# A change to a kernel

A Trainium2 kernel in raw Bass. Each change is traced through the code before it is run; then its result is given, and at the end why.

## The inputs

From the reference program:

~~~python
D_MODEL = 1024
BATCH = 1
SEQ = 256
DEPTH = 2
DEC_BATCH = 8
DEC_SEQ = 1
PAST_LEN = 2048
PAGE_SIZE = 128
N_AB_LAYERS = (DEPTH + 1) // 2
N_C_LAYERS = DEPTH // 2
CHUNK = 64
GLA_HEADS = 4
GLA_DK = D_MODEL // 2 // GLA_HEADS
GLA_DV = D_MODEL // GLA_HEADS
GLA_KEY = GLA_HEADS * GLA_DK
GLA_VAL = GLA_HEADS * GLA_DV
GLA_RANK = 16
GLA_NORMALIZER = 16.0
SSD_INNER = D_MODEL
SSD_HEADDIM = 64
SSD_HEADS = SSD_INNER // SSD_HEADDIM
SSD_STATE = 128
SSD_GROUPS = 2
SSD_CONV = 4
SSD_CONV_DIM = SSD_INNER + 2 * SSD_GROUPS * SSD_STATE
HG_EXPAND = 128
HG_HEADS = D_MODEL // HG_EXPAND
HG_F = HG_HEADS * HG_EXPAND
HG_I = D_MODEL
HG_DI = HG_I // HG_HEADS
N_EXPERTS = 16
N_GROUPS = 4
EXPERTS_PER_GROUP = N_EXPERTS // N_GROUPS
TOP_K = 2
D_FF_EXPERT = 512
ALPHA = (2 * DEPTH) ** 0.25
BETA = (8 * DEPTH) ** -0.25
EPS = 1e-5
AB_SPLITS = (GLA_KEY, GLA_KEY, GLA_VAL, GLA_VAL, GLA_RANK, SSD_INNER, SSD_CONV_DIM, SSD_HEADS)
AB_IN = sum(AB_SPLITS)
C_IN = sum(C_SPLITS)
~~~

The reference program's inputs, by name, type and shape:

~~~text
x_prompt: float32 [1, 256, 1024]
x_sample: float32 [8, 1, 1024]
state_gla: float32 [1, 8, 4, 128, 256]
state_ssd: float32 [1, 8, 16, 128, 64]
state_conv: float32 [1, 8, 3, 1536]
state_hgrn: float32 [1, 8, 8, 128, 128]
w_in_ab: float32 [1, 1024, 5664]
w_gk2: float32 [1, 16, 512]
b_gk2: float32 [1, 512]
gla_norm_w: float32 [1, 256]
conv_w: float32 [1, 4, 1536]
conv_b: float32 [1, 1536]
dt_bias: float32 [1, 16]
a_log: float32 [1, 16]
d_skip: float32 [1, 16]
ssd_norm_w: float32 [1, 1024]
w_out_ab: float32 [1, 2048, 1024]
w_in_c: float32 [1, 1024, 4096]
lower_bounds: float32 [2, 1024]
hg_norm_w: float32 [1, 128]
w_out_c: float32 [1, 1024, 1024]
router_w: float32 [1024, 16]
router_bias: float32 [16]
w_gate: float32 [2, 16, 1024, 512]
w_up: float32 [2, 16, 1024, 512]
w_down: float32 [2, 16, 512, 1024]
ln1_w: float32 [2, 1024]
ln1_b: float32 [2, 1024]
ln2_w: float32 [2, 1024]
ln2_b: float32 [2, 1024]
~~~

## The kernel

This version passes the check below. Parts that the changes do not touch are left out, as marked.

~~~python
from contextlib import ExitStack
import concourse.bass as bass
from concourse import mybir
F32 = mybir.dt.float32
ALU = mybir.AluOpType
ACT = mybir.ActivationFunctionType
AX = mybir.AxisListType.X
P = 128
D = 1024
DC = D // P
NP = 256
NB = 8
T = NP + NB
DEPTH = 2
ALPHA = (2 * DEPTH) ** 0.25
EPS = 1e-5
C = 64
NC = NP // C
# ... lines 19 to 29 left out
NORM_GLA, NORM_SSD, NORM_HG = 256, 512, 128
# ... lines 31 to 42 left out
Q0, K0, VV0, G0, Z0, XS0, B0, C0 = 0, 4, 8, 16, 24, 32, 40, 42
# ... lines 44 to 51 left out
AB_AHEAD, AB_GLA, AB_SSD = 6, 8, 32
HEAD_FEED = (4, 4, 4, 5, 4, 4, 4, 4, 4, 4, 4, 3)
HEAD_POINTS = (sum(HEAD_FEED[:4]), sum(HEAD_FEED[:7]), sum(HEAD_FEED))
AB_POINTS = [AB_GLA] + [(DC * AB_GLA + HEAD_POINTS[2] * h + at) // DC for h in range(4) for at in HEAD_POINTS]
# ... lines 56 to 63 left out
def trunk_program(nc, ins, outs):
# ... lines 65 to 67 left out
    with ExitStack() as ctx:
        def sb(name, shape, dt=F32):
            return ctx.enter_context(nc.sbuf_tensor(name, shape, dt))
        sems = {}
        def sem(name):
            if name not in sems:
                sems[name] = ctx.enter_context(nc.semaphore(name))
            return sems[name]
        bank = [ctx.enter_context(nc.psum_tensor(f"bank{i}", [P, 512], F32)) for i in range(8)]
        ring = sb("ring", [P, SLOTS, SLOT_W])
        xT = sb("xT", [P, DC, T])
        A = sb("A", [P, AB_CHUNKS, T])
        W = sb("W", [P, 10880])
        ident = sb("ident", [P, P])
        ones = sb("ones", [P, P])
# ... lines 83 to 102 left out
        eps_col = sb("eps_col", [P, 1])
        def area(base, *shape):
            n = 1
            for s in shape:
                n *= s
            assert base + n <= W.shape[1]
            v = W[:, base:base + n]
            if len(shape) == 2:
                v = v.rearrange("p (a b) -> p a b", a=shape[0])
            if len(shape) == 3:
                v = v.rearrange("p (a b c) -> p a b c", a=shape[0], b=shape[1])
            return v
# ... lines 115 to 123 left out
        AB_IN0, GLA_ST0, SSD_ST0, AB_OUT0, MOE0 = 0, 11, 13, 15, 19
# ... lines 125 to 139 left out
        C_IN0 = MOE0 + MOE_SLOTS
# ... lines 141 to 143 left out
        MOE1 = C_OUT0 + 2
        def c_in(g):
            return (C_IN0 if g < 4 else C_IN4 - 4) + g
        PLACE = [0, 1, 0, 1, 0, 1, 0, 1, 0, 1, 0, 2, 3, 4, 5, 2, 3, 1, 0]
# ... lines 148 to 154 stand in the diff
        NTH_HALF = [sum(IN_MOE[m] and PLACE[m] == PLACE[n] for m in range(n + 1)) for n in range(len(PLACE))]
        FILLED = ("first_filled", "slot_filled")
# ... lines 157 to 169 left out
        class Steps:
            def __init__(self, eng, name):
                self.eng, self.sem, self.n = eng, sem(name), 0
            def add(self, ins):
                ins.then_inc(self.sem, 1)
                self.n += 1
            def settle(self):
                self.eng.wait_ge(self.sem, self.n)
            def run(self, ins):
                self.add(ins)
                self.settle()
# ... lines 181 to 208 left out
        def _(sp):
# ... lines 210 to 231 left out
            def fill(n, src):
                if n in EXTRA_FREE:
                    name, value = EXTRA_FREE[n]
                    sp.wait_ge(sem(name), value)
                elif BEFORE[n] >= 0:
                    name, value = last_reader(BEFORE[n])
                    sp.wait_ge(sem(name), value)
                sp.dma_start(place_of(n), src).then_inc(sem(f"slot_filled{PLACE[n]}"), 16)
# ... lines 240 to 303 left out
        gkg = sb("gkg", [P, 4, T])
# ... lines 305 to 317 left out
        hid = area(9856, FF)
# ... lines 319 to 324 left out
        lnm = area(0, T)
        lnr = area(512, T)
        def head_area(h):
            b = 3072 * (h % 2)
            names = {}
            for i, n in enumerate(["G", "E1", "E2", "EL", "EG", "QD"]):
                names[n] = area(b + 256 * i, NP)
            names["ktm"] = area(b + 1536, NC, P)
            names["vtm"] = area(b + 2048, NC, 256)
# ... lines 334 to 340 stand in the diff
            n0, heads = (HG_ST0, 8) if layer else (GLA_ST0, 4)
# ... lines 342 to 349 stand in the diff
        def c_bank(m):
            return bank[1 + 6 * (m % 2)]
        def dec_update(b, dv):
            at = b * dv % 512
            return bank[6][:, at:at + dv]
# ... lines 355 to 358 left out
        def read_turned(layer, J):
            return bank[4][:, 256:256 + J * NB] if layer else bank[2][:, 400:400 + J * NB]
# ... lines 361 to 387 left out
        def _(pool):
# ... lines 389 to 422 left out
            def store_prompt_state(layer, h, dv, dst_p):
                pool.wait_ge(sem("heads_states_ready"), 4 * layer + h + 1)
                pool.dma_start(dst_p[0, 0, h], ST[:, h % 2, NC - 1, 0:dv]).then_inc(
# ... lines 426 to 429 left out
            def gate_head_gla(h):
# ... lines 431 to 435 left out
                st.settle()
                for j in range(2):
# ... lines 438 to 444 stand in the diff
                st.settle()
                pool.sem_inc(sem("heads_gated"), 1)
            def gate_head_hg(h):
# ... lines 448 to 454 stand in the diff
            def gate_z(first, end):
                for c in range(Z0 + first, Z0 + end):
# ... lines 457 to 509 left out
            def norm_adds(k, bcol):
                for i, c in enumerate(NORM_ADDS["pool"]):
# ... lines 512 to 523 left out
                if h in (2, 4, 6):
                    gate_head_hg(h // 2 - 1)
# ... lines 526 to 532 stand in the diff
            stage_end(pool, 6)
            expert_start(1)
# ... lines 535 to 539 left out
        def _(pe):
# ... lines 541 to 576 left out
            def gated_heads(layer, nh, dv, qa, ka, va, v_ready, between, fill):
                H0, J = 4 * layer, dv // P
                per = 512 // dv
                F = NB // per
                F0 = 16 * layer
                def turn_v(h):
                    n = H0 + h
# ... lines 584 to 586 left out
                    for c in range(NC):
                        for j in range(J):
                            tr = pe.transpose(bank[c // per][0:C, (c % per) * dv + j * P:(c % per) * dv + (j + 1) * P],
                                              va(h, j)[:, c * C:(c + 1) * C], ident[:, :])
                    tr.then_inc(sem("heads_v_turned"), 1)
                def scores(h):
                    hb, n = head_area(h), H0 + h
                    pe.wait_ge(sem("heads_prepared"), n + 1)
# ... lines 595 to 601 stand in the diff
                    mm.then_inc(sem("heads_scores_ready"), 1)
                    for c in range(NC):
                        s = slice(c * C, (c + 1) * C)
                        tr = pe.transpose(bank[3][0:C, c * P:(c + 1) * P], hb["EL"][:, s], ident[:, :])
                    tr.then_inc(sem("heads_k_turned"), 1)
                def update(h):
                    hb = head_area(h)
                    pe.wait_ge(sem("heads_kv_copied"), 3 * (H0 + h) + 3)
                    for c in range(NC):
                        mm = pe.matmul(bank[c // per][:, (c % per) * dv:(c % per + 1) * dv], hb["ktm"][0:C, c, :],
                                       hb["vtm"][0:C, c, 0:dv], start=True, stop=True)
                    mm.then_inc(sem("heads_updates_ready"), 1)
                def decode(h, q):
                    for i in quarters(layer, q):
                        if i >= 1:
                            pe.wait_ge(sem("heads_dec_updated"), F0 + F * h + i)
                        for b in range(per * i, per * (i + 1)):
                            for j in range(J):
                                tr = pe.transpose(dec_update(b, dv)[:, j * P:(j + 1) * P],
                                                  va(h, j)[:, NP + b:NP + b + 1].to_broadcast([P, P]), ident[:, :])
                        tr.then_inc(sem("heads_dec_spread"), 1)
                def outputs(h):
                    hb, n = head_area(h), H0 + h
# ... lines 625 to 640 stand in the diff
                    if h + 1 < nh:
                        pe.wait_ge(sem("heads_kv_copied"), 3 * n + 6)
                    for i in range(NB // 4):
                        for q in range(4):
                            b = 4 * i + q
                            mm = pe.matmul(bank[3][32 * q:32 * q + 32, i * dv:(i + 1) * dv],
# ... lines 647 to 666 stand in the diff
                between()
                scores(0)
                update(0)
                for h in range(nh):
                    decode(h, 0)
                    fill(h, 0)
                    if h + 1 < nh:
                        turn_v(h + 1)
                    fill(h, 1)
# ... lines 676 to 682 stand in the diff
                    fill(h, 4)
                    decode(h, 2)
                    fill(h, 5)
                    fill(h, 6)
                    decode(h, 3)
                    fill(h, 7)
                    outputs(h)
                    fill(h, 9)
# ... lines 691 to 699 stand in the diff
                for c in range(NCS):
                    s = slice(c * CS, (c + 1) * CS)
                    pe.transpose(t[:, 16 * c:16 * c + 16], dtT[:, 1, s], ident[0:16, 0:16])
                    pe.transpose(t[:, 32 + 16 * c:48 + 16 * c], dtT[:, 0, s], ident[0:16, 0:16])
                pe.transpose(t[0:NB, 64:80], dtT[:, 0, NP:T], ident[0:16, 0:16])
                for c in range(NCS):
                    pe.matmul(t[:, 80 + 16 * c:96 + 16 * c],
                              dtT[:, 1, (c + 1) * CS - 1:(c + 1) * CS].to_broadcast([16, P]), ident[0:16, 0:16],
                              start=True, stop=True)
                for b in range(NB):
                    mm = pe.matmul(t[:, 112 + 16 * b:128 + 16 * b],
                                   dtT[:, 2, NP + b:NP + b + 1].to_broadcast([16, P]), ident[0:16, 0:16],
# ... lines 712 to 720 left out
            for g in range(2):
# ... lines 722 to 746 left out
                def square_sums(of):
                    pe.wait_ge(sem("ssd_squared"), of + 1)
# ... lines 749 to 819 left out
            def out_part(m, part):
                slot_ready(pe, AB_OUT0 + m // 2)
                w = slot(AB_OUT0 + m // 2, 16)
                for c in part:
                    src = A[:, (VV0 + c) if c < 8 else (XS0 + c - 8), :]
                    if c >= 8:
                        pe.wait_ge(sem("ssd_finished"), c - 7)
                    mm = pe.matmul(out_bank(m)[:, 0:T], w[:, c, (m % 2) * P:(m % 2 + 1) * P], src,
                                   start=(c == 0), stop=(c == 15))
# ... lines 829 to 835 stand in the diff
            out_part(2, gla_half)
            out_part(3, gla_half)
# ... lines 838 to 874 left out
            def experts(n0, layer):
# ... lines 876 to 882 left out
                def turn_tokens(i):
                    b, c0 = i // 2, 4 * (i % 2)
                    for c in range(c0, c0 + 4):
                        tr = pe.transpose(bank[4 + i][:, (c % 4) * P:(c % 4 + 1) * P],
                                          xT[:, c, b * P:(b + 1) * P], ident[:, :])
                    tr.then_inc(sem("xtm_turned"), 1)
# ... lines 889 to 937 left out
                def turn_hidden(p):
                    pe.wait_ge(sem("moe_hidden"), p + 2)
                    for f in range(4):
                        tr = pe.transpose(bank[0][:, f * P:(f + 1) * P], hid[:, f * P:(f + 1) * P], ident[:, :])
                    tr.then_inc(sem("moe_turned"), 1)
# ... lines 943 to 965 left out
                def turn_weights(q0):
                    for q in range(q0, q0 + 4):
# ... lines 968 to 972 left out
                        pe.transpose(bank[4 + q % 4][:, NP:T], WS2[0:NB, 2 * q:2 * q + 2, :].rearrange("p e s -> p (e s)"),
                                     ident[0:NB, 0:NB]).then_inc(sem("pt_turned"), 1)
# ... lines 975 to 1001 left out
                with pe.If(flag > 0):
                    pe.wait_ge(sem("over_gates"), 3 * layer + 1)
                    for b in range(2):
                        tr = pe.transpose(bank[7][0:16, b * P:(b + 1) * P], rt[:, 6, b, :], ident[:, :])
                    tr.then_inc(sem("over_gates"), 1)
# ... lines 1007 to 1078 left out
                project_c(m)
            gated_heads(1, 8, 128, lambda h: A[:, h, :], lambda h: A[:, 32 + h, :], lambda h, j: A[:, VAL0 + h, :],
# ... lines 1081 to 1087 stand in the diff
            experts(MOE1, 1)
            norm_squares(3)
            pe.sem_inc(sem("stage_ended"), 1)
        @block.scalar
        def _(act):
# ... lines 1093 to 1100 left out
            def exps(layer, h):
                hb, n = head_area(h), 4 * layer + h
# ... lines 1103 to 1107 left out
                act.activation(hb["E1"], hb["E1"], ACT.Exp).then_inc(sem("heads_exps"), 1)
                act.wait_ge(sem("heads_exps"), n + 1)
            def small_exp():
                act.wait_ge(sem("small_loaded"), 48)
                act.activation(small[:, 2:3], small[:, 1:2], ACT.Exp).then_inc(sem("a_exp"), 1)
            def bound_tanh():
                act.wait_ge(sem("lb_steps"), 2)
                act.activation(lbc[:, 0, :], lbc[:, 2, :], ACT.Tanh, scale=0.5).then_inc(sem("lb_steps"), 1)
            def gate_logs(out, z, n):
# ... lines 1117 to 1119 left out
                act.activation(out, out, ACT.Ln, bias=1.0).then_inc(sem("gates_ln"), 1)
            def dt_exp():
                act.wait_ge(sem("dt_steps"), 1)
                act.activation(dtT[:, 2, :], dtT[:, 1, :], ACT.Exp).then_inc(sem("dt_steps"), 1)
            def take_ab(m):
                c = AB_ORDER[m]
                act.wait_ge(sem("in0_ready"), m + 1)
                if c in GATED:
                    i = GATED.index(c)
                    if i >= 12:
                        act.wait_ge(sem("z_gated"), i - 11)
                    elif i >= 8:
                        act.wait_ge(sem("heads_gated"), (i - 8) // 2 + 1)
                    act.activation(gate_tanh(c), ab_bank(m)[:, 0:T], ACT.Tanh, scale=0.5).then_inc(sem("in0_tanh"), 1)
                act.copy(A[:, c, :], ab_bank(m)[:, 0:T]).then_inc(sem("in0_copied"), 1)
            def conv_tanh(point):
                for c in CONV_FILLS[point]:
                    i = CONV.index(c)
                    act.wait_ge(sem("conv_done"), i + 1)
                    act.activation(A[:, c, :], conv_acc(c), ACT.Tanh).then_inc(sem("conv_tanh"), 1)
            def fill_ab(h, i):
                for m in range(AB_POINTS[3 * h + i], AB_POINTS[3 * h + i + 1]):
# ... lines 1142 to 1147 stand in the diff
            take_ab(1)
            gate_logs(dtT[:, 1, :], dtT[:, 0, :], 1)
            take_ab(2)
            dt_exp()
            take_ab(3)
            exps(0, 0)
# ... lines 1154 to 1160 stand in the diff
                    hb = head_area(h)
                    act.wait_ge(sem("heads_v_turned"), (H0 + h) + 1)
                    for i in range(NC // per):
                        act.copy(hb["vtm"][0:C, per * i:per * (i + 1), 0:dv],
                                 bank[i][0:C, :].rearrange("p (c v) -> p c v", v=dv)).then_inc(sem("heads_kv_copied"), 1)
                    if per == NC:
                        act.sem_inc(sem("heads_kv_copied"), 1)
                def copy_k(h):
                    hb = head_area(h)
                    act.wait_ge(sem("heads_k_turned"), (H0 + h) + 1)
# ... lines 1171 to 1181 stand in the diff
                            slot_ready(act, (HG_ST0 if layer else GLA_ST0) + i)
                    for b in range(NB):
                        s = decode_state(layer, h, b)
                        mul = act.activation(s, s, ACT.Copy, scale=decx[:, h, b:b + 1])
                    mul.then_inc(sem("heads_decayed"), 1)
                exps(layer, 1)
                st.run(act.activation(decx[:, 0:nh, :], (gkg[:, 0:4, NP:T] if layer == 0 else A[:, 8:16, NP:T]), ACT.Exp))
                copy_v(0)
                between()
                copy_k(0)
                decay_states(0)
                for h in range(nh):
# ... lines 1194 to 1199 stand in the diff
                    if h + 2 < nh:
# ... lines 1201 to 1217 stand in the diff
                st.add(act.copy(s_tm[:, :, :], t[:, 0:64].rearrange("p (a h) -> p a h", h=16)))
                st.add(act.copy(s_dd[0:NB, :], t[0:NB, 64:80]))
                st.add(act.copy(s_el[:, :, :], t[:, 80:112].rearrange("p (a h) -> p a h", h=16)))
                st.add(act.copy(s_egd[:, :, :], t[:, 112:240].rearrange("p (a h) -> p a h", h=16)))
                st.settle()
# ... lines 1223 to 1229 stand in the diff
            st.add(act.activation(s_w[:, :, :], s_w[:, :, :], ACT.Exp))
            st.add(act.activation(s_el[:, :, :], s_el[:, :, :], ACT.Exp))
            st.settle()
            act.sem_inc(sem("w_steps"), 1)
            for g in range(2):
                act.wait_ge(sem("ssd_turned"), g + 1)
                st.add(act.copy(s_bdec[0:NB, :], bank[7][0:NB, 0:P]))
                st.add(act.copy(s_btm[:, :, :], bank[4][:, 256:512].rearrange("p (c k) -> p c k", k=P)))
                st.settle()
                act.sem_inc(sem("ssd_btm_copied"), 1)
                m0 = AB_SSD + 6 * g
# ... lines 1241 to 1248 stand in the diff
                        e = s_E[:, c, 2 * pr:2 * pr + 2, :]
                        st.add(act.activation(e, e, ACT.Exp))
                    if pr in (0, 2):
                        take_ab(m0 + 1 + pr // 2)
                st.settle()
                act.sem_inc(sem("ssd_exps"), 1)
                take_ab(m0 + 3)
                take_ab(m0 + 4)
                act.wait_ge(sem("ssd_update_ready"), 2 * g + 1)
                st.run(act.copy(s_S[:, 0, :], bank[7][:, :]))
                act.sem_inc(sem("ssd_state0"), 1)
                act.wait_ge(sem("eg_steps"), 2 * g + 1)
                st.run(act.copy(s_eg[:, :], bank[5][:, :]))
                act.sem_inc(sem("eg_steps"), 1)
                for i in range(2):
                    act.wait_ge(sem("ssd_reads_ready"), 2 * g + i + 1)
                    act.copy(s_read[:, i, :], bank[5 + 2 * i][:, :]).then_inc(sem("ssd_reads_copied"), 1)
# ... lines 1266 to 1268 left out
                st.run(act.activation(s_sq[:, :, :], A[:, XS0 + 4 * g:XS0 + 4 * g + 4, :], ACT.Square,
                                      scale=NORM_SSD ** -0.5))
# ... lines 1271 to 1276 left out
            def norm_part(k, bcol, after):
                act.preload_act_table_set("natural_log_exp_and_others")
                for c in range(DC):
                    act.wait_ge(sem("norm_centered"), DC * k + c + 1)
                    act.activation(lnsq[:, c, :], xT[:, c, :], ACT.Square, scale=D ** -0.5).then_inc(
# ... lines 1282 to 1284 left out
                act.activation(lnr[:, :], lnr[:, :], ACT.Exp, scale=-0.5).then_inc(sem("norm_roots"), 1)
# ... lines 1286 to 1292 left out
            def experts(layer):
                E0 = E_N * layer
                act.wait_ge(sem("moe_logits"), 3 * layer + 1)
                act.copy(logits4, bank[2][:, 0:T]).then_inc(sem("moe_logits"), 1)
# ... lines 1297 to 1302 left out
                for i in range(4):
                    act.wait_ge(sem("xtm_turned"), 4 * layer + i + 1)
                    act.copy(xtm[:, i // 2, (i % 2) * 512:(i % 2 + 1) * 512], bank[4 + i][:, :]).then_inc(
# ... lines 1306 to 1313 left out
                def turned(p):
                    act.wait_ge(sem("moe_turned"), p + 1)
                    act.copy(hT, bank[0][:, :]).then_inc(sem("hT_copied"), 1)
                def copies(pair, p):
# ... lines 1318 to 1321 left out
                    act.copy(Y[:, 0:512], bank[4][:, :]).then_inc(sem("y_copied0"), 1)
                def weights_turned(q0):
                    for q in range(q0, q0 + 4):
                        act.wait_ge(sem("pt_turned"), 8 * layer + q + 1)
                        act.copy(PT[:, q, :], bank[4 + q % 4][:, 0:T]).then_inc(sem("pt_copied"), 1)
# ... lines 1327 to 1338 left out
                with act.If(flag > 0):
                    with act.Fori(0, E_N) as e:
# ... lines 1341 to 1343 left out
                        act.copy(ogb, bank[6][:, 0:NP]).then_inc(sem("over_sel"), 1)
# ... lines 1345 to 1357 left out
            def forget_logs():
                act.wait_ge(sem("hg_steps"), 1)
                act.activation(A[:, 8:16, :], A[:, 8:16, :], ACT.Ln).then_inc(sem("hg_steps"), 1)
            def take_c(m):
                c = C_ORDER[m]
                func, scale = ((ACT.Silu, 1.0), (ACT.Tanh, 0.5), (ACT.Copy, 1.0), (ACT.Silu, 1.0))[c // 8]
                act.wait_ge(sem("in1_ready"), m + 1)
                act.activation(A[:, c, :], c_bank(m)[:, 0:T], func, scale=scale).then_inc(sem("in1_copied"), 1)
# ... lines 1366 to 1378 stand in the diff
            experts(1)
            norm_part(3, V_LN2B + 8, None)
            stage_end(act, 7)
        @block.vector
        def _(dve):
# ... lines 1384 to 1387 left out
            dve.tensor_reduce(quarter[:, :], ident[:, :].rearrange("p (q e) -> p e q", q=4)[:, 0:E_N, :], AX, ALU.add
# ... lines 1389 to 1430 left out
            def conv_silu(c):
                dve.wait_ge(sem("conv_tanh"), CONV.index(c) + 1)
# ... lines 1433 to 1441 left out
            def fill_ab(h, i):
# ... lines 1443 to 1446 left out
            def gated_heads(layer, nh, dv, qa, ka, ga, oa, scale, q_ready, fill):
                H0, J = 4 * layer, dv // P
# ... lines 1449 to 1452 left out
                def prep(h):
                    hb = head_area(h)
# ... lines 1455 to 1461 left out
                def prods(h):
                    hb = head_area(h)
                    dve.wait_ge(sem("heads_exps"), (H0 + h) + 1)
# ... lines 1465 to 1469 left out
                    st.add(dve.scalar_tensor_tensor(hb["QD"], q[:, 0:NP], scale, hb["EG"], ALU.mult, ALU.mult))
                    st.settle()
                    dve.sem_inc(sem("heads_prepared"), 1)
                def queries(h):
                    st.run(dve.tensor_scalar(QS[:, h % 2, :], qa(h)[:, NP:T], scale, None, ALU.mult))
                    dve.sem_inc(sem("heads_queries"), 1)
                def mask(h):
                    dve.wait_ge(sem("heads_scores_ready"), (H0 + h) + 1)
# ... lines 1478 to 1481 left out
                def states(h):
                    hb, n = head_area(h), H0 + h
# ... lines 1484 to 1486 left out
                    for c in range(NC):
                        u = bank[c // per][:, (c % per) * dv:(c % per + 1) * dv]
                        if c == 0:
                            st.run(dve.tensor_copy(ST[:, h % 2, 0, 0:dv], u))
                        else:
                            st.run(dve.scalar_tensor_tensor(ST[:, h % 2, c, 0:dv], ST[:, h % 2, c - 1, 0:dv],
                                                            hb["EG"][:, (c + 1) * C - 1:(c + 1) * C], u, ALU.mult, ALU.add))
                    dve.sem_inc(sem("heads_states_ready"), 1)
                def decode(h, q):
                    if q == 0:
                        dve.wait_ge(sem("heads_decayed"), H0 + h + 1)
                    for i in quarters(layer, q):
                        dve.wait_ge(sem("heads_dec_spread"), F0 + F * h + i + 1)
                        for b in range(per * i, per * (i + 1)):
                            s = decode_state(layer, h, b)
# ... lines 1502 to 1521 stand in the diff
                mask(0)
                queries(0)
                states(0)
                for h in range(nh):
                    decode(h, 0)
                    if h + 1 < nh:
# ... lines 1528 to 1534 stand in the diff
                    decode(h, 2)
                    if h + 1 < nh:
                        queries(h + 1)
                    if h + 2 < nh:
# ... lines 1539 to 1567 stand in the diff
            st.run(dve.tensor_tensor(s_w[:, :, :], s_el[:, :, :], s_tm[:, 0:2, :], ALU.subtract))
            dve.sem_inc(sem("w_steps"), 1)
            dve.wait_ge(sem("w_steps"), 2)
            st.run(dve.tensor_tensor(s_w[:, :, :], s_w[:, :, :], s_tm[:, 2:4, :], ALU.mult))
            for g in range(2):
                hs = slice(8 * g, 8 * g + 8)
                def per_head(a, n, w=64):
                    return a.rearrange("p (h o) -> p h o", o=1).to_broadcast([n, 8, w])
                h8 = lambda t: t.rearrange("p (h v) -> p h v", h=8)
                dve.wait_ge(sem("ssd_turned"), g + 1)
                for c in range(NCS):
                    xp = h8(bank[1 + c][:, :])
                    st.add(dve.tensor_tensor(h8(s_xdt[:, c, :]), xp, per_head(s_tm[:, 2 + c, hs], P), ALU.mult))
                    st.add(dve.tensor_tensor(h8(s_xw[:, c, :]), xp, per_head(s_w[:, c, hs], P), ALU.mult))
# ... lines 1582 to 1591 left out
                def sums_read(of):
                    dve.wait_ge(sem("ssd_square_sums"), of + 1)
                    st.run(dve.tensor_scalar(gkg[:, of, :], bank[3][:, 0:T], EPS, None, ALU.add))
                    dve.sem_inc(sem("ssd_normed"), 1)
                def distances(pr):
# ... lines 1597 to 1602 left out
                    st.settle()
# ... lines 1604 to 1614 left out
                decode_states(4)
                if g == 0:
# ... lines 1617 to 1624 stand in the diff
                    st.run(dve.tensor_tensor(s_E[:, c, :, :], s_E[:, c, :, :],
                                             s_g0[:, c, :].rearrange("p (o t) -> p o t", o=1).to_broadcast([P, 8, P]), ALU.mult))
# ... lines 1627 to 1630 left out
                st.run(dve.tensor_tensor(h8(s_S[:, 1, :]), h8(s_S[:, 0, :]), per_head(s_el[:, 1, hs], P), ALU.mult))
# ... lines 1632 to 1665 left out
            def layer_norm(k, src, wcol, bcol):
# ... lines 1667 to 1671 left out
                def scale(c):
# ... lines 1673 to 1780 left out
            def experts(layer):
# ... lines 1782 to 1816 left out
                with dve.If(flag > 0):
# ... lines 1818 to 1820 left out
                    with dve.Fori(0, E_N) as e:
                        x = E0 + e
                        dve.tensor_copy(osel, ident[0:16, bass.ds(e, 1)].to_broadcast([16, P])).then_inc(sem("over_sel"), 1)
# ... lines 1824 to 1932 left out
~~~

## The check

Each version is built for the chip and then run in the instruction-level simulator with its race detector on. The run must end, and the outputs must be finite and agree with the reference within bounds. A version can fail by a data race, a semaphore race, a deadlock, NaN or inf, wrong values, a read of memory that it has not written, or a refusal by the build. The simulator fills memory that was never written with NaN and refuses most reads of bytes that still belong to an earlier tile. The race detector takes semaphore waits and drains, with what follows from them, as order. Queue order serves between TensorE's matmuls and transposes, except in the row-tile case below; on another engine it does not order a compute instruction's write after an earlier compute instruction's read, whatever the distance. It also counts as data races, when nothing orders them, two engines on one PSUM bank and 32-partition quadrant, reads included; two matmuls from different row tiles of one tiling mode into one bank and quadrant; and two Pool instructions in which different Q7 cores both read or both write the same 16 partitions, the cores being counted from each operand's start partition. A wait on an engine's compute instruction covers its earlier compute instructions. Most reads of SBUF or PSUM bytes last written under another tensor's name are refused, padding included.

## Change 1, to the kernel above

~~~diff
--- before.py
+++ after.py
@@ -148,7 +148,7 @@
         PLACE += [(4, 5, 2, 3, 1, 0, SLOTS)[k % 7] for k in range(MOE_SLOTS)]
         PLACE += [4, 5, 2, 3, 1, 0, 4, 5, 2, 3, 4, 5]
         PLACE += [(2, 3, SLOTS, 1, 0, 4, 5)[k % 7] for k in range(MOE_SLOTS)]
-        EXTRA_FREE = {MOE0 + 6: ("out0_ready", 8), MOE1 + 2: ("heads_finished", 2)}
+        EXTRA_FREE = {MOE0 + 6: ("out0_ready", 8), MOE1 + 2: ("heads_gated", 12)}
         NTH = [PLACE[:n + 1].count(PLACE[n]) for n in range(len(PLACE))]
         HALF_W = SLOT_W // 2
         IN_MOE = [MOE0 <= n < C_IN0 or n >= MOE1 for n in range(len(PLACE))]
@@ -334,7 +334,8 @@
             return names
         SC = area(6144, 2, NP)
         ST = W[:, 6656:8704].rearrange("p (i c v) -> p i c v", i=2, c=NC)
-        SQ = area(8704, 2, T)
+        HSQ = area(8704, 512)
+        hms = sb("hms", [P, 2, 4])
         QS = area(9232, 2, NB)
         READ = area(9248, 512)
         def decode_state(layer, h, b):
@@ -342,8 +343,9 @@
             return states(n0 + b // HALF, heads)[:, b % HALF, h, :]
         def ssd_state(g, b):
             return states(SSD_ST0 + b // HALF, 16)[:, b % HALF, 8 * g:8 * g + 8, :]
-        def means(layer):
-            return gkg[:, :, :] if layer == 0 else A[:, 8:16, :]
+        def tokens(layer, dv):
+            flat = A[:, Z0:Z0 + 2, :].rearrange("p a t -> p (a t)")[:, 0:512] if layer == 0 else HSQ[:, 256:512]
+            return flat.rearrange("p (i v) -> p i v", v=dv)
         every32 = ident[:, :].rearrange("p (q r) -> p q r", r=32)[:, :, 0]
         def c_copied(eng, chunk):
             eng.wait_ge(sem("in1_copied"), C_ORDER.index(chunk) + 1)
@@ -438,7 +440,8 @@
                     g = A[:, G0 + 2 * h + j, :]
                     st.add(pool.tensor_tensor(g, g, gate_tanh(G0 + 2 * h + j), ALU.mult))
                 st.settle()
-                pool.wait_ge(sem("heads_squared"), h + 1)
+                pool.wait_ge(sem("heads_out_placed"), h + 1)
+                pool.wait_ge(sem("heads_reads_placed"), h + 1)
                 for j in range(2):
                     o = A[:, VV0 + 2 * h + j, :]
                     st.add(pool.tensor_tensor(o, o, A[:, G0 + 2 * h + j, :], ALU.mult))
@@ -448,7 +451,8 @@
                 c_copied(pool, OGATE0 + h)
                 g = A[:, OGATE0 + h, :]
                 st.run(pool.tensor_scalar(g, g, cols[:, V_HGN:V_HGN + 1], None, ALU.mult))
-                pool.wait_ge(sem("heads_squared"), 4 + h + 1)
+                pool.wait_ge(sem("heads_out_placed"), 4 + h + 1)
+                pool.wait_ge(sem("heads_reads_placed"), 4 + h + 1)
                 o = A[:, 16 + h, :]
                 st.run(pool.tensor_tensor(o, o, g, ALU.mult))
                 pool.sem_inc(sem("heads_gated"), 1)
@@ -526,7 +530,7 @@
             for h in range(3, 8):
                 gate_head_hg(h)
             prompt_states_stored(12)
-            pool.wait_ge(sem("heads_out_ready"), 12)
+            pool.wait_ge(sem("heads_reads_ready"), 12)
             store_states(HG_ST0, 8, hg_s, "hg_stored")
             stage_end(pool, 5)
             norm_adds(2, V_LN1B + 8)
@@ -595,7 +599,7 @@
                     if h >= 1:
                         pe.wait_ge(sem("heads_scores_masked"), n)
                     if h >= 2:
-                        pe.wait_ge(sem("heads_normed"), n - 1)
+                        pe.wait_ge(sem("heads_reads_placed"), n - 1)
                     for c in range(NC):
                         s = slice(c * C, (c + 1) * C)
                         mm = pe.matmul(score_bank(layer)[0:C, s], hb["E2"][:, s], hb["E1"][:, s], start=True, stop=True)
@@ -625,16 +629,21 @@
                     pe.wait_ge(sem("heads_scores_masked"), n + 1)
                     pe.wait_ge(sem("heads_states_ready"), n + 1)
                     if h >= 1:
-                        pe.wait_ge(sem("heads_out_copied"), n)
-                        pe.wait_ge(sem("heads_squared"), n)
-                    for j in range(J):
-                        for c in range(NC):
-                            s = slice(c * C, (c + 1) * C)
-                            o = bank[5][:, j * NP + c * C:j * NP + (c + 1) * C]
-                            pe.matmul(o, hb["vtm"][0:C, c, j * P:(j + 1) * P], SC[0:C, h % 2, s], start=True, stop=(c == 0))
+                        pe.wait_ge(sem("heads_out_placed"), n)
+                    for i in range(2):
+                        o = [bank[5][C * k:C * k + C, i * dv:(i + 1) * dv] for k in range(2)]
+                        for k in range(2):
+                            c = 2 * i + k
+                            mm = pe.matmul(o[k], SC[0:C, h % 2, c * C:(c + 1) * C], hb["vtm"][0:C, c, 0:dv],
+                                           start=True, stop=(c == 0))
+                        for k in range(2):
+                            c = 2 * i + k
                             if c > 0:
-                                pe.matmul(o, ST[:, h % 2, c - 1, j * P:(j + 1) * P], hb["QD"][:, s], start=False, stop=True)
-                        if j == 0:
+                                mm = pe.matmul(o[k], hb["QD"][:, c * C:(c + 1) * C], ST[:, h % 2, c - 1, 0:dv],
+                                               start=False, stop=True)
+                        if i == 1:
+                            mm.then_inc(sem("heads_out_ready"), 1)
+                        else:
                             fill(h, 8)
                     pe.wait_ge(sem("heads_queries"), n + 1)
                     pe.wait_ge(sem("heads_dec_updated"), F0 + F * (h + 1))
@@ -647,20 +656,19 @@
                                            QS[:, h % 2, b:b + 1].to_broadcast([P, 32]), decode_state(layer, h, b),
                                            start=True, stop=True)
                     mm.then_inc(sem("heads_reads_ready"), 1)
-                def turn_reads(h):
-                    pe.wait_ge(sem("heads_reads_copied"), (H0 + h) + 1)
+                def turn_out(h):
+                    n = H0 + h
+                    pe.wait_ge(sem("heads_scaled"), n + 1)
                     for i in range(NB // 4):
                         for j in range(J):
                             mm = pe.matmul(read_turned(layer, J)[:, j * NB + 4 * i:j * NB + 4 * i + 4],
                                            READ[:, i * dv + j * P:i * dv + (j + 1) * P], every32, start=True, stop=True)
-                    mm.then_inc(sem("heads_out_ready"), 1)
-                def sums(h):
-                    n = H0 + h
-                    pe.wait_ge(sem("heads_queries"), n + 2 if h + 1 < nh else n + 1)
-                    pe.wait_ge(sem("heads_squared"), n + 1)
+                    mm.then_inc(sem("heads_reads_turned"), 1)
                     for j in range(J):
-                        mm = pe.matmul(bank[2][:, 0:T], ones[:, :], SQ[:, j, :], start=(j == 0), stop=(j == J - 1))
-                    mm.then_inc(sem("heads_square_sums"), 1)
+                        for i in range(2):
+                            tr = pe.transpose(bank[5][:, j * NP + i * P:j * NP + (i + 1) * P],
+                                              tokens(layer, dv)[:, i, j * P:(j + 1) * P], ident[:, :])
+                    tr.then_inc(sem("heads_out_turned"), 1)
                 turn_v(0)
                 if layer == 0:
                     feed(4)
@@ -676,7 +684,7 @@
                     decode(h, 1)
                     fill(h, 2)
                     if h >= 1:
-                        sums(h - 1)
+                        turn_out(h - 1)
                     fill(h, 3)
                     if h + 1 < nh:
                         scores(h + 1)
@@ -691,9 +699,8 @@
                     if h + 1 < nh:
                         update(h + 1)
                     fill(h, 10)
-                    turn_reads(h)
                     fill(h, 11)
-                sums(nh - 1)
+                turn_out(nh - 1)
             def decays_token_major():
                 pe.wait_ge(sem("dt_steps"), 2)
                 t = bank[6]
@@ -829,7 +836,7 @@
                 if part[-1] == 15:
                     mm.then_inc(sem("out0_ready"), 1)
             gla_half, ssd_half = list(range(8)), list(range(8, 16))
-            pe.wait_ge(sem("gla_finished"), 1)
+            pe.wait_ge(sem("heads_gated"), 4)
             out_part(0, gla_half)
             out_part(1, gla_half)
             square_sums(1)
@@ -1081,7 +1088,7 @@
                         lambda h: c_copied(pe, VAL0 + h), lambda: project_c(11), feed_c)
             pe.sem_inc(sem("stage_ended"), 1)
             def head_ready(c):
-                pe.wait_ge(sem("heads_finished"), 1 if c < 7 else 2)
+                pe.wait_ge(sem("heads_gated"), 4 + c + 1)
             out_project(C_OUT0, 2, 8, lambda c: A[:, 16 + c, :], "out1", 2, head_ready)
             norm_squares(2)
             pe.sem_inc(sem("stage_ended"), 1)
@@ -1142,6 +1149,12 @@
                     take_ab(m)
                 if 3 * h + i >= 2:
                     conv_tanh(3 * h + i - 2)
+            def late_ab(h):
+                for m in range(AB_POINTS[3 * h + 2], AB_POINTS[3 * h + 3]):
+                    take_ab(m)
+                    if m == AB_POINTS[3 * h + 3] - 1:
+                        conv_tanh(3 * h)
+                    yield
             small_exp()
             take_ab(0)
             gate_logs(gka[:, :, :], gkz[:, :, :], 1)
@@ -1154,7 +1167,7 @@
             take_ab(4)
             take_ab(5)
             bound_tanh()
-            def gated_heads(layer, nh, dv, between, fill):
+            def gated_heads(layer, nh, dv, between, fill, late_fill):
                 H0, J = 4 * layer, dv // P
                 per = 512 // dv
                 def copy_v(h):
@@ -1171,11 +1184,24 @@
                     act.copy(hb["ktm"][0:C, :, :], bank[3][0:C, :].rearrange("p (c k) -> p c k", k=P)).then_inc(
                         sem("heads_kv_copied"), 1)
                 def squares(h):
-                    act.wait_ge(sem("heads_out_copied"), (H0 + h) + 1)
-                    o = A[:, (VV0 + 2 * h if layer == 0 else 16 + h):(VV0 + 2 * h if layer == 0 else 16 + h) + J, :]
-                    st.add(act.activation(SQ[:, 0:J, :], o, ACT.Square, scale=dv ** -0.5))
-                    st.settle()
-                    act.sem_inc(sem("heads_squared"), 1)
+                    n = H0 + h
+                    act.wait_ge(sem("heads_out_ready"), n + 1)
+                    act.activation(HSQ[:, 0:2 * dv], bank[5][:, 0:2 * dv], ACT.Square, scale=dv ** -0.5).then_inc(
+                        sem("heads_squared"), 1)
+                    act.wait_ge(sem("heads_reads_ready"), n + 1)
+                    act.activation(READ[:, 0:2 * dv], bank[3][:, 0:2 * dv], ACT.Square, scale=dv ** -0.5).then_inc(
+                        sem("heads_squared"), 1)
+                def roots(h):
+                    n = H0 + h
+                    act.preload_act_table_set("natural_log_exp_and_others")
+                    act.wait_ge(sem("heads_sums"), n + 1)
+                    st.run(act.activation(hms[:, h % 2, :], hms[:, h % 2, :], ACT.Ln, bias=eps_col[:, :]))
+                    act.activation(hms[:, h % 2, :], hms[:, h % 2, :], ACT.Exp, scale=-0.5).then_inc(sem("heads_roots"), 1)
+                def place_out(h):
+                    o0 = VV0 + 2 * h if layer == 0 else 16 + h
+                    act.wait_ge(sem("heads_out_turned"), H0 + h + 1)
+                    act.copy(A[:, o0:o0 + J, 0:NP], bank[5][:, 0:J * NP].rearrange("p (j t) -> p j t", j=J)).then_inc(
+                        sem("heads_out_placed"), 1)
                 def decay_states(h):
                     if h == 0:
                         for i in range(2):
@@ -1194,6 +1220,8 @@
                     if h + 1 < nh:
                         copy_v(h + 1)
                     fill(h, 0)
+                    if h >= 1:
+                        place_out(h - 1)
                     if h + 1 < nh:
                         copy_k(h + 1)
                     fill(h, 1)
@@ -1201,17 +1229,13 @@
                         exps(layer, h + 2)
                     if h + 1 < nh:
                         decay_states(h + 1)
-                    fill(h, 2)
+                    late = late_fill(h)
+                    next(late)
                     squares(h)
-                    if layer == 1 and h == nh - 2:
-                        roots(layer, nh, 0, nh - 1)
-                if layer == 1:
-                    roots(layer, nh, nh - 1, nh)
-            def roots(layer, nh, h0, h1):
-                act.wait_ge(sem("heads_normed"), 4 * layer + h1)
-                of = means(layer)[:, h0:h1, :]
-                st.run(act.activation(of, of, ACT.Ln))
-                act.activation(of, of, ACT.Exp, scale=-0.5).then_inc(sem("heads_roots"), 1)
+                    next(late)
+                    roots(h)
+                    next(late)
+                place_out(nh - 1)
             def copy_decays():
                 act.wait_ge(sem("tm_steps"), 1)
                 t = bank[6]
@@ -1223,7 +1247,7 @@
                 act.sem_inc(sem("tm_steps"), 1)
                 take_ab(6)
                 take_ab(7)
-            gated_heads(0, 4, 256, copy_decays, fill_ab)
+            gated_heads(0, 4, 256, copy_decays, fill_ab, late_ab)
             conv_tanh(10)
             stage_end(act, 1)
             act.wait_ge(sem("w_steps"), 1)
@@ -1241,8 +1265,6 @@
                 take_ab(m0)
                 if g == 0:
                     conv_tanh(11)
-                else:
-                    roots(0, 4, 0, 4)
                 for pr in range(4):
                     act.wait_ge(sem("ssd_diffs"), 4 * g + pr + 1)
                     for c in range(NCS):
@@ -1366,13 +1388,18 @@
             def fill_c(h, i):
                 for m in range(C_POINTS[3 * h + i], C_POINTS[3 * h + i + 1]):
                     take_c(m)
+            def late_c(h):
+                yield
+                fill_c(h, 2)
+                yield
+                yield
             for m in range(9):
                 take_c(m)
             forget_logs()
             take_c(9)
             exps(1, 0)
             take_c(10)
-            gated_heads(1, 8, 128, lambda: take_c(11), fill_c)
+            gated_heads(1, 8, 128, lambda: take_c(11), fill_c, late_c)
             stage_end(act, 5)
             norm_part(2, V_LN1B + 8, "sigmoid_and_others")
             stage_end(act, 6)
@@ -1502,20 +1529,29 @@
                             up = dve.scalar_tensor_tensor(s, dec_update(b, dv), ka(h)[:, NP + b:NP + b + 1], s,
                                                           ALU.mult, ALU.add)
                         up.then_inc(sem("heads_dec_updated"), 1)
-                def copy_reads(h):
-                    dve.wait_ge(sem("heads_reads_ready"), (H0 + h) + 1)
-                    dve.tensor_copy(READ[:, 0:2 * dv], bank[3][:, 0:2 * dv]).then_inc(sem("heads_reads_copied"), 1)
-                def finish(h):
-                    dve.wait_ge(sem("heads_out_ready"), (H0 + h) + 1)
-                    o = oa(h)
-                    st.add(dve.tensor_copy(o[:, :, 0:NP], bank[5][:, 0:J * NP].rearrange("p (j t) -> p j t", j=J)))
-                    st.add(dve.tensor_copy(o[:, :, NP:T], read_turned(layer, J).rearrange("p (j b) -> p j b", j=J)))
+                def sums(h):
+                    n = H0 + h
+                    for i, squares in enumerate((HSQ, READ)):
+                        dve.wait_ge(sem("heads_squared"), 2 * n + i + 1)
+                        red = dve.tensor_reduce(hms[:, h % 2, 2 * i:2 * i + 2],
+                                                squares[:, 0:2 * dv].rearrange("p (i v) -> p i v", v=dv), AX, ALU.add)
+                        st.add(red)
                     st.settle()
-                    dve.sem_inc(sem("heads_out_copied"), 1)
-                def norm(h):
-                    dve.wait_ge(sem("heads_square_sums"), (H0 + h) + 1)
-                    st.run(dve.tensor_scalar(ga(h), bank[2][:, 0:T], EPS, None, ALU.add))
-                    dve.sem_inc(sem("heads_normed"), 1)
+                    dve.sem_inc(sem("heads_sums"), 1)
+                def scaled(h):
+                    dve.wait_ge(sem("heads_roots"), H0 + h + 1)
+                    for i in range(2):
+                        st.add(dve.tensor_scalar(READ[:, i * dv:(i + 1) * dv], bank[3][:, i * dv:(i + 1) * dv],
+                                                 hms[:, h % 2, 2 + i:3 + i], None, ALU.mult))
+                    for i in range(2):
+                        st.add(dve.tensor_scalar(tokens(layer, dv)[:, i, :], bank[5][:, i * dv:(i + 1) * dv],
+                                                 hms[:, h % 2, i:i + 1], None, ALU.mult))
+                    st.settle()
+                    dve.sem_inc(sem("heads_scaled"), 1)
+                def place_reads(h):
+                    dve.wait_ge(sem("heads_reads_turned"), H0 + h + 1)
+                    dve.tensor_copy(oa(h)[:, :, NP:T], read_turned(layer, J).rearrange("p (j b) -> p j b", j=J)).then_inc(
+                        sem("heads_reads_placed"), 1)
                 prep(0)
                 prep(1)
                 prods(0)
@@ -1528,7 +1564,7 @@
                         prods(h + 1)
                     decode(h, 1)
                     if h >= 1:
-                        norm(h - 1)
+                        place_reads(h - 1)
                     fill(h, 0)
                     if h + 1 < nh:
                         mask(h + 1)
@@ -1539,29 +1575,15 @@
                         prep(h + 2)
                     fill(h, 1)
                     decode(h, 3)
-                    copy_reads(h)
+                    sums(h)
                     if h + 1 < nh:
                         states(h + 1)
-                    finish(h)
+                    scaled(h)
                     fill(h, 2)
-                def finish_heads(hs):
-                    last = hs[-1] + 1
-                    dve.wait_ge(sem("heads_roots"), 1 + layer * (2 if last == nh else 1))
-                    dve.wait_ge(sem("heads_gated"), H0 + last)
-                    for h in hs:
-                        st.add(dve.tensor_tensor(oa(h), oa(h), ga(h).rearrange("p (o t) -> p o t", o=1).to_broadcast([P, J, T]),
-                                                 ALU.mult))
-                    st.settle()
                 if layer == 0:
                     convs(3 * nh)
-                    norm(nh - 1)
-                    return finish_heads
-                finish_heads(range(nh - 1))
-                dve.sem_inc(sem("heads_finished"), 1)
-                norm(nh - 1)
-                finish_heads([nh - 1])
-                dve.sem_inc(sem("heads_finished"), 1)
-            finish_gla = gated_heads(0, 4, 256, lambda h: A[:, Q0 + h, :], lambda h: A[:, K0 + h, :], lambda h: gkg[:, h, :],
+                place_reads(nh - 1)
+            gated_heads(0, 4, 256, lambda h: A[:, Q0 + h, :], lambda h: A[:, K0 + h, :], lambda h: gkg[:, h, :],
                         lambda h: A[:, VV0 + 2 * h:VV0 + 2 * h + 2, :], HEAD_SCALE,
                         lambda h: chunk_copied(dve, Q0 + h, K0 + h), fill_ab)
             stage_end(dve, 1)
@@ -1617,8 +1639,6 @@
                     convs(13)
                     convs(14)
                 else:
-                    finish_gla(range(4))
-                    dve.sem_inc(sem("gla_finished"), 1)
                     sums_read(0)
                 dve.wait_ge(sem("ssd_exps"), g + 1)
                 for c in range(NCS):
~~~

### Trace

1. Inventory, in diff order.
 - EXTRA_FREE[MOE1+2] now waits `heads_gated` 12.
 - `SQ` becomes `HSQ` (W 8704..9216); new `hms` [P,2,4]. `means` becomes `tokens` (A chunks 24-25 in layer 0, HSQ 256:512 in layer 1).
 - Pool: both gates wait for `heads_out_placed` and `heads_reads_placed`; the HG store waits `heads_reads_ready` 12.
 - PE: scores wait `heads_reads_placed`; outputs are token-major in bank 5; `turn_out` replaces `turn_reads` and `sums`; out_part and `head_ready` wait `heads_gated`.
 - Act: `late_ab`, `late_c`, two squares, `roots` per head, `place_out`.
 - DVE: `sums`, `scaled`, `place_reads`; `finish_heads` is gone.

2. Token-major layout. Chunk c=2i+k goes to partitions 64k..64k+63, columns i*dv. Partition p, block i is token 128i+p. `turn_out` transposes block (i,j) to bank 5 columns j*NP+i*P, so columns are tokens 0..255. `SC[0:C]` holds [source, query], so as stationary operand it gives [query, v] with `vtm`; QD with ST contracts over the key dimension. Correct.

3. Do the accumulation bits survive? For i=0, c=0 clears quadrants 0-1 and c=1 clears quadrants 2-3; the ST product for c=1 adds. For i=1, c=2 and c=3 clear again, after the i=0 sums are finished, and both ST products follow. By the Trainium skill's PSUM page `first_mm` clears bits, not data, per bank and quadrant, so block 0 data remain. K=64 matmuls all start at row 0: no second row tile.

4. Statistics. Squares carry scale dv^-0.5, so each reduce gives a mean over v; `hms[...,0:2]` is for prompt blocks, `2:4` for decode. Ln with bias eps, then Exp with -0.5, gives the reciprocal root. In each column block a bank 3 quadrant holds one decode row repeated 32 times; `every32` picks partitions 0, 32, 64, 96. All operands are fp32, and each DVE scale has one PSUM tensor input plus an SBUF pointer scalar: legal. The writer of `eps_col` is left out.

5. HSQ and READ reuse. Act squares(h) overwrites HSQ after its own wait in roots(h-1) on `heads_sums`. READ was last read by turn_out(h-1), which precedes outputs(h) on PE; squares waits `heads_reads_ready` first. DVE `sums` settles before `scaled` overwrites READ. `hms` alternates and each scaled settles. Tokens(h) are rewritten only after squares of h+1, whose PE signal follows turn_out(h).

6. Banks in the loop. turn_out(h-1) writes bank 5 after `heads_scaled`, hence after the act square and the DVE scale. outputs(h) waits `heads_out_placed` n. Bank 3: scores(h+1) follows turn_out(h-1) and so scaled(h-1); outputs(h) then waits copy_k(h+1) through 3n+6. For the last head turn_out(nh-2) gives the wait. Bank 2 in layer 0: turn_out(h-1) comes after scaled(h-1), which follows mask(h) on DVE; scores(h+1) waits n-1+... with n=H0+h+1, that is H0+h, the count place_reads(h-1) gives. This is closed.

7. Generator counts. AB_POINTS is [8,10,11,14,16,17,20,22,23,26,28,29,32]; the late span is three chunks per head, so three `next` calls meet three yields, with `conv_tanh(3h)` before the third. `late_c` also yields three times.

8. Does act lateness deadlock? In head 0, chunk 11 completes at piece offset 32 (PE fill 7), chunk 12 at 40 (fill 9), chunk 13 at 48 (fill 11). Act takes 11, squares after outputs, takes 12, roots, takes 13. PE reaches fill 9 without roots. DVE states(1) needs update(1), after fill 9; scaled(0) then needs roots(0). No cycle; offsets repeat for h=3. In head h, act fill(h,0) may need PE fill 3, past turn_out(h-1), which needs only scaled(h-1), finished from the prior head's roots. DVE's place_reads(h-1) likewise. A DVE wait on conv_tanh(3h) inside fill(h,1) would be fatal; the body of that fill is left out, yet 15 conv points for 12 chunks suggest the silu trails by three.

9. Removed waits. The old `finish` waited on PE past outputs(h). Next DVE overwrite of QD, prods(h+2), follows decode(h+1,0), whose spread comes after outputs(h) on PE. ST(h+2) is written after sums(h+1). SC(h+2) needs scores(h+2). vtm(h+2) is copied after turn_v(h+2). All later on PE than outputs(h).

10. Gating. placed(h) covers prompt columns by act and decode columns by DVE; pool settles, then increments `heads_gated`; PE reads after 4 or 4+c+1. Count 12 for the slot fill comes after act's and DVE's last placements. HG store on `heads_reads_ready` 12 follows the PE wait for `heads_dec_updated`. `heads_out_ready` now rises before that wait; the wait for the GLA store is left out.

11. Layer 0 tokens in A chunks 24-25. The last 12 projected chunks (m 32..43) are taken after place_out(3), and Z seems to be among them. AB_ORDER and the location of `conv_acc` are left out; no printed line shows an overlap.

12. Layer 1 tail. `head_ready(0)` needs only `heads_gated` 5, where `heads_finished` 1 used to imply that DVE had finished reading banks 4 and 5 for head 7. After turn_out(7), PE may enter out_project while act place_out(7) reads bank 5 and DVE place_reads(7) reads bank 4. If a first out1 bank is 4 or 5 this is a bank race. The banks of out_project and any wait inside it are left out. Layer 0 has the stronger `heads_gated` 4, which covers both placements.

13. Weighing. Printed lines show no failure: arithmetic, counts and reuse close. The riskiest new access is the shared READ/HSQ scratch, closed by `act.wait_ge(sem("heads_reads_ready"), n + 1)` and the wait on `heads_sums`. The open exposure is step 12, then step 11; both would be data races. The forecast is a pass, with a race as the main alternative.

Verdict before the run: it passes the check (chance of passing: 66 in 100).

### Result

The version failed with a data race.

~~~text
PsumBankConflict: PSUM bank conflict (core 0): PE WRITE(bank2) and the earlier DVE READ(bank2) both use PSUM bank 2, partitions 0-31, and nothing orders them: the earlier instruction is DVE instruction #236 and engine PE is only synchronized with DVE instructions through #235.
Prior Instruction I-6912 : DVE TensorCopy wait:S[heads_reads_turned]>=4 out=[dt.float32@A_set+3952:[[11616, 128], [264, 2], [1, 8]]] in=[dt.float32@bank2_set+400:[[512, 128], [1, 16]]]  update:S[heads_reads_placed]++1
Current Instruction I-1596 :  PE Matmult out=[dt.float32@bank2_set:[[512, 128], [1, 128]]] in=[dt.float32@ident_set:[[128, 128], [1, 128]], dt.float32@A_set+8576:[[11616, 128], [1, 128]]] start_tensor_calc=True stop_tensor_calc=True is_transpose=True tile_size=(128, 128) tile_position=(0, 0) 
~~~

## Trying a fix

The earlier instruction, DVE #236, is `place_reads(3)` of layer 0: it waits for `heads_reads_turned` 4 and reads bank 2 from column 400. The current PE transpose writes bank 2 from A offset 8576 = 32*264 + 128, that is `XS0` chunk 32, token 128. It is likely the left-out SSD turning, whose results DVE reads in `bank[1 + c]`. PE is ordered only through #235. The change made the last bank 2 read a copy outside `Steps`, and no printed PE wait covers it before SSD; `heads_gated` 4 comes later. PE needs `heads_reads_placed` 4 first. Layer 1 has the same slip with banks 4 and 5 after `turn_out(7)`. Waits for both placements after `turn_out(nh - 1)` cover both layers.

~~~diff
--- before.py
+++ after.py
@@ -702,4 +702,6 @@
                     fill(h, 11)
                 turn_out(nh - 1)
+                pe.wait_ge(sem("heads_out_placed"), H0 + nh)
+                pe.wait_ge(sem("heads_reads_placed"), H0 + nh)
             def decays_token_major():
                 pe.wait_ge(sem("dt_steps"), 2)
~~~

The counts reach 4 after layer 0 and 12 after layer 1, so PE cannot reuse banks 2, 4 or 5 before the last copies complete. Both copies need PE only through `turn_out`. The new risk is a deadlock if `convs(12)` needs later PE work, but `w_steps` 1, which act needs before chunk 32, already follows `convs(12)` on DVE. A hidden race in left-out later stages is the larger remaining risk. Chance of passing: 82 in 100.

The patched version passed the check.

The run confirms that PE waits for both placements remove the reported race without a deadlock; the patched version was not run on a chip. The patch cures the fault by holding PE until both copies complete. It gives up the overlap of later PE work with them. The Act wait and both layer 1 waits were not tested alone. Naming the SSD turning as the writer and calling `convs(12)` safe rested partly on left-out lines. The try stated the slip of layer 1 as a fact, but the banks of `out_project` and any wait inside it are left out, so it is only a suspicion.

## Why change 1 failed

The Trainium skill's PSUM page makes the hazard one of bank and quadrant, so disjoint columns do not help. It also says that a sequencer increment after an instruction does not signal that instruction's completion. A stage handoff by such an increment therefore does not cover a copy that only carries `then_inc`. The body of `stage_end` and the PE waits before the SSD turning are left out, so which handoff ordered PE before the change is inferred; the message shows only that PE was ordered through DVE #235 and not #236.

Before the change, `finish` ended in `st.settle()` and `norm(nh - 1)` used `st.run`, so DVE's bank reads had completed before its handoff.

On a chip (not run) an overlap of this pair would be a PSUM collision: error 1004, with wrong data read.

The trace in hindsight. Step 12 came closest and closed layer 0 wrongly: "Layer 0 has the stronger `heads_gated` 4, which covers both placements." That wait stands before `out_part(0, gla_half)`. It was assumed to precede every later PE use of banks 2 and 5. The printed DVE code `xp = h8(bank[1 + c][:, :])` after `ssd_turned` shows that PE fills bank 2 for the SSD stage too, and the message shows such a write without that order.

Step 6 declared bank 2 closed after looking only inside the head loop. Step 9 listed removed waits but not the `st.settle()` of `finish` or the `st.run` of `norm`, although the new `place_reads(nh - 1)` directly precedes `stage_end(dve, 1)` with neither.

Step 8 leaned on the number of conv points for an unseen fill body; that was conjecture.

The layer 1 suspicion of step 12 was reasonable but stays untested. The patched version leaves `head_ready` unchanged but makes PE wait for both counts to reach 12 before `out_project`, so its pass does not show whether the failing version was safe there.

Step 13 said that the printed lines show no failure and named the READ/HSQ scratch as the riskiest access. The printed diff already showed the bank 2 read left without a completion wait before `stage_end(dve, 1)`.

To carry over. When a settled PSUM read at a stage's end is replaced by one with only `then_inc`, check that its own engine waits for that count before the handoff, or that the next access by another engine to the bank and quadrant is ordered after that count in some other way. Look for that access in the next stage too, whatever the columns.
